# A change to a kernel

A Trainium2 kernel in Tile for eight cores. Each change is traced through the code before it is run; then its result is given, and at the end why.

## The inputs

From the reference program:

~~~python
D_MODEL = 1024
BATCH = 1
SEQ = 1024
DEPTH = 2
MEM_LEN = 256
N_EVEN = (DEPTH + 1) // 2
N_ODD = DEPTH // 2
EPS = 1e-6
A_HEADS = 4
A_WIDTH = D_MODEL // 2
HEAD_DIM = A_WIDTH // A_HEADS
IDX_HEADS = 16
IDX_DIM = 64
TOPK_MAX = 256
Q_BLOCK = 128
ROPE_THETA = 500000.0
POOL_WINDOWS = (2, 4, 8, 16)
B_WIDTH = D_MODEL - A_WIDTH
POOL_GROUP = B_WIDTH // len(POOL_WINDOWS)
AB_SIZES = (A_WIDTH, A_WIDTH, A_WIDTH, B_WIDTH, IDX_HEADS * IDX_DIM, IDX_HEADS, IDX_DIM)
IN_AB = sum(AB_SIZES)
AB_SPLITS = [int(s) for s in np.cumsum(AB_SIZES)[:-1]]
D_CONV = D_MODEL
CONV_WIDTH = 31
C_HEADS = 4
C_HEAD_DIM = D_MODEL // C_HEADS
D_FF = -(-8 * D_MODEL // (3 * 256)) * 256
kernel_name = 'hybrid_dsa_pool_conformer_trunk'
~~~

The reference program's inputs, by name, type and shape, before any split over the cores:

~~~text
x: bfloat16 [1, 1024, 1024]
mem: bfloat16 [1, 256, 1024]
norm_mix: bfloat16 [2, 1024]
norm_cross: bfloat16 [2, 1024]
norm_mem: bfloat16 [2, 1024]
norm_ffn: bfloat16 [2, 1024]
w_in_ab: bfloat16 [1, 1024, 3152]
a_q_norm: bfloat16 [1, 128]
a_k_norm: bfloat16 [1, 128]
pool_w: bfloat16 [1, 4, 128, 128]
pool_scale: bfloat16 [1, 512]
w_out_ab: bfloat16 [1, 1024, 1024]
conv_w_in: bfloat16 [1, 1024, 2048]
conv_b_in: bfloat16 [1, 2048]
conv_dw_w: bfloat16 [1, 31, 1024]
conv_dw_b: bfloat16 [1, 1024]
conv_ln_g: bfloat16 [1, 1024]
conv_ln_b: bfloat16 [1, 1024]
conv_w_out: bfloat16 [1, 1024, 1024]
cross_wq: bfloat16 [2, 1024, 1024]
cross_wk: bfloat16 [2, 1024, 1024]
cross_wv: bfloat16 [2, 1024, 1024]
cross_q_norm: bfloat16 [2, 256]
cross_k_norm: bfloat16 [2, 256]
cross_wo: bfloat16 [2, 1024, 1024]
ffn_w_gate: bfloat16 [2, 1024, 2816]
ffn_w_up: bfloat16 [2, 1024, 2816]
ffn_w_down: bfloat16 [2, 2816, 1024]
~~~

## The kernel

This version passes the check below.

~~~python
import numpy as np
import concourse.bass as bass
from concourse import mybir
F32 = mybir.dt.float32
BF = mybir.dt.bfloat16
H16 = mybir.dt.float16
AF = mybir.ActivationFunctionType
OP = mybir.AluOpType
AX = mybir.AxisListType
PSUM = bass.MemoryType.PSUM
NEG = -1.0e30
EPS = 1e-6
ROUNDS = 12
D0 = 0.5006
def input_shard_spec():
    c8 = ("core_b", "hbm")
    a8 = ("core_a", "core_b", "hbm")
    return {
        "x": (None, a8, None),
        "cross_wk": ("core_a", None, c8),
        "cross_wv": ("core_a", None, c8),
        "norm_mem": ("core_a", None),
        "cross_q_norm": ("core_a", None),
        "cross_k_norm": ("core_a", None),
        "conv_dw_w": (None, None, a8),
        "conv_dw_b": (None, a8),
        "ffn_w_gate": (None, None, a8),
        "ffn_w_up": (None, None, a8),
        "ffn_w_down": (None, a8, None),
    }
def _tables():
    t = np.arange(1024, dtype=np.float32)
    tab = np.zeros((1024, 128), np.float32)
    def cs(half):
        rot = 2 * half
        inv = (np.float32(500000.0) ** (-np.arange(half, dtype=np.float32) * np.float32(2.0) / np.float32(rot))).astype(np.float32)
        ang = (t[:, None] * inv[None, :]).astype(np.float32)
        return np.cos(ang.astype(np.float64)).astype(np.float32), np.sin(ang.astype(np.float64)).astype(np.float32)
    c, s = cs(16)
    tab[:, 0:16], tab[:, 16:32] = c, s
    c, s = cs(8)
    tab[:, 32:40], tab[:, 40:48] = c, s
    tab[:, 48] = t
    tab[:, 49] = np.where(t < 256, 2.0 ** -11, 3.0e38)
    tab[:, 50] = np.where(t < 128, 0.0, 1.0)
    tab[:, 51:59] = np.arange(8)[None, :]
    i = np.arange(16)
    for g in range(4):
        w = 2 ** (g + 1)
        for r in range(8):
            tab[r * 128:(r + 1) * 128, 64 + g * 16:80 + g * 16] = 1.0 / np.minimum(r * 128 + i + 1, w)
    return tab
def kernel(tc, ins, outs):
    nc = tc.nc
    out = outs[0]
    tab_d = nc.inline_tensor(_tables(), name="pos_tab")
    id_d = nc.inline_tensor(np.eye(128, dtype=np.float32), name="ident_tab")
    kidx_d = nc.inline_tensor(np.arange(1024).astype(np.float32)[None, :], name="kidx_tab")
    from contextlib import ExitStack
    es = ExitStack()
    with es:
        P = lambda name, bufs=1, **k: es.enter_context(tc.tile_pool(name=name, bufs=bufs, **k))
        con = P("con")
        wp = P("wp", 4)
        fwp = P("fw")
        wk2 = P("work", 2)
        sm = P("small", 3)
        per = P("per")
        gp = P("gp", 2)
        ps = P("ps", 3, space=PSUM)
        ps1 = P("ps1", 2, space=PSUM)
        def big(shape, dtype=F32):
            return ps.tile(shape, dtype, name="big", tag="big")
        def one(shape, dtype=F32):
            return ps1.tile(shape, dtype, name="one", tag="one")
        def xst(dtype=F32):
            return wk2.tile([128, 512], dtype, name="xs", tag="xs", bufs=3)
        def small(n, name):
            return sm.tile([128, n], F32, name=name, tag=name)
        x_bf = con.tile([128, 1024], BF, name="x_bf")
        for hf in range(2):
            nc.sync.dma_start(out=x_bf[:, hf * 512:(hf + 1) * 512], in_=ins["x"][0, :, hf * 512:(hf + 1) * 512])
        ident = con.tile([128, 128], F32, name="ident")
        nc.scalar.dma_start(out=ident[:], in_=id_d[:, :])
        def gain(name, l, eng=None):
            t = gp.tile([128, 1024], BF, name="gain", tag="gain")
            (eng or nc.gpsimd).dma_start(out=t[:], in_=ins[name][l, :].partition_broadcast(128))
            return t
        g_mix0 = gain("norm_mix", 0, nc.scalar)
        W = ins["w_in_ab"][0, :, :].rearrange("(k p) n -> p k n", p=128)
        wik = con.tile([128, 8, 80], BF, name="wik")
        nc.sync.dma_start(out=wik[:], in_=W[:, :, 3072:3152])
        pidg = nc.gpsimd.partition_id()
        pids = nc.sync.partition_id()
        pidv = nc.vector.partition_id()
        tab = con.tile([128, 128], F32, name="tab")
        nc.gpsimd.dma_start(out=tab[:], in_=tab_d[bass.ds(pidg * 128, 128), :])
        def rowb(name, ap, n, dtype=BF, eng=None):
            t = con.tile([128, n], dtype, name=name)
            (eng or nc.gpsimd).dma_start(out=t[:], in_=ap.partition_broadcast(128))
            return t
        gk = rowb("gk", ins["a_k_norm"][0, :], 128)
        gq = rowb("gq", ins["a_q_norm"][0, :], 128)
        id_h = con.tile([128, 128], H16, name="id_h")
        id_b = con.tile([128, 128], BF, name="id_b")
        ones_c = con.tile([128, 1], BF, name="ones_c")
        nc.vector.memset(ones_c[:], 1.0)
        mhalf = con.tile([128, 16], F32, name="mhalf")
        nc.vector.memset(mhalf[:], -0.5)
        colrows = con.tile([128, 128], BF, name="colrows")
        h = con.tile([128, 1024], F32, name="h")
        nc.vector.memset(h[:, 0:256], 0.0)
        warm = h[:, 0:256].bitcast(BF) if hasattr(h[:, 0:256], "bitcast") else None
        if warm is not None:
            wps = big([128, 512])
            for i in range(16):
                nc.tensor.matmul(wps[:], lhsT=warm[:, 0:128], rhs=warm[:], start=True, stop=True)
        ik_s = per.tile([128, 256], BF, name="ik_s")
        ik_a = per.tile([128, 8, 256], BF, name="ik_a")
        k_s = per.tile([128, 1024], BF, name="k_s")
        k_a = per.tile([128, 8, 1024], BF, name="k_a")
        v_s = per.tile([128, 512], H16, name="v_s")
        v_a = per.tile([128, 8, 512], H16, name="v_a")
        uh_s = per.tile([128, 64], H16, name="uh_s")
        uh_a = per.tile([128, 8, 64], H16, name="uh_a")
        xgB = per.tile([128, 8, 512], H16, name="xgB")
        yr = per.tile([128, 8, 128], H16, name="yr")
        mk_s = per.tile([128, 1024], BF, name="mk_s")
        mk_a = per.tile([128, 8, 1024], BF, name="mk_a")
        mv_s = per.tile([128, 512], H16, name="mv_s")
        mv_a = per.tile([128, 8, 512], H16, name="mv_a")
        GR = [list(range(8))]
        blk = {}
        def block(n, tiles):
            if "es" in blk:
                blk["es"].close()
            blk["es"] = es.enter_context(ExitStack())
            blk["cc"] = blk["es"].enter_context(tc.collective(replica_groups=GR, shared_outs=[t[:] for t in tiles], sems=n))
            blk["i"] = 0
        def sem():
            blk["i"] += 1
            return blk["cc"], blk["cc"].sems[blk["i"] - 1]
        block(6, (ik_a, k_a, v_a, uh_a, mk_a, mv_a))
        def gather(dst, src):
            cc, s = sem()
            inc = cc.remote_dma_broadcast_einops(dst, src, remote_sem=s, repeat="R p f -> S p R f")
            cc.wait_inc(s, inc, acquire=[dst])
        def a2a(dst, src):
            cc, s = sem()
            inc = cc.remote_dma_broadcast_einops(dst, src, remote_sem=s, rearrange="R P S F -> S P R F")
            cc.wait_inc(s, inc, acquire=[dst])
        def rsq(dst, src, mul, add):
            n = src.shape[1]
            t = sm.tile([128, 16], F32, name="rsq_t", tag="rsq_t")
            nc.vector.tensor_scalar(out=t[:, 0:n], in0=src, scalar1=mul, scalar2=add, op0=OP.mult, op1=OP.add)
            nc.gpsimd.tensor_tensor(out=dst, in0=t[:, 0:n], in1=mhalf[:, 0:n], op=OP.pow)
        def junk(n):
            t = wk2.tile([128, 1024], BF, name="junk", tag="junk", bufs=1)
            return t[:, 0:n]
        HALVES = ((0, 512), (512, 512))
        def row_rstd(src, parts=HALVES):
            ss = small(4, "ss")
            for i, (c0, f) in enumerate(parts):
                nc.scalar.activation(out=junk(f), in_=src[:, c0:c0 + f], func=AF.Square, scale=1.0 / 32.0, accum_out=ss[:, i:i + 1])
            t = small(1, "sst")
            nc.vector.tensor_scalar(out=t[:], in0=ss[:, 0:1], scalar1=ss[:, 1:2], scalar2=EPS, op0=OP.add, op1=OP.add)
            if len(parts) == 3:
                t2 = small(1, "sst2")
                nc.vector.tensor_scalar(out=t2[:], in0=t[:], scalar1=ss[:, 2:3], scalar2=None, op0=OP.add)
                t = t2
            r = small(1, "rstd")
            nc.gpsimd.tensor_tensor(out=r[:], in0=t[:], in1=mhalf[:, 0:1], op=OP.pow)
            return r
        def evac(psrc, outs_, sl):
            if "hi" in outs_:
                d = sl(outs_["hi"])
                nc.scalar.copy(out=d, in_=psrc)
                nc.vector.tensor_tensor(out=sl(outs_["lo"]), in0=psrc, in1=d, op=OP.subtract)
            if "h16" in outs_:
                nc.scalar.copy(out=sl(outs_["h16"]), in_=psrc)
        def norm_T(src, gain, outs_, col0=0, parts=HALVES):
            rstd = row_rstd(src, parts)
            for hf in range(2):
                xs = xst()
                nc.vector.scalar_tensor_tensor(out=xs[:], in0=src[:, hf * 512:(hf + 1) * 512], scalar=rstd[:],
                                               in1=gain[:, hf * 512:(hf + 1) * 512], op0=OP.mult, op1=OP.mult)
                pt = one([128, 4, 128])
                for c in range(4):
                    nc.tensor.transpose(pt[:, c, :], xs[:, c * 128:(c + 1) * 128], ident[:])
                evac(pt[:], outs_, lambda t: t[:, hf * 4:(hf + 1) * 4, col0:col0 + 128])
        xgq = [t[:].rearrange("p a b -> p (a b)")[:, q * 2048:(q + 1) * 2048].rearrange("p (r f) -> p r f", r=8) for t in (v_a, xgB) for q in range(2)]
        def norm_G(src, gain, parts=HALVES):
            rstd = row_rstd(src, parts)
            xs_ = wk2.tile([128, 1024], H16, name="p", tag="p")
            xg_ = wk2.tile([128, 8, 128], H16, name="pTs", tag="pTs")
            for hf in range(2):
                xs = xs_[:, hf * 512:(hf + 1) * 512]
                nc.vector.scalar_tensor_tensor(out=xs, in0=src[:, hf * 512:(hf + 1) * 512], scalar=rstd[:],
                                               in1=gain[:, hf * 512:(hf + 1) * 512], op0=OP.mult, op1=OP.mult)
                pt = one([128, 4, 128], H16)
                for c in range(4):
                    nc.tensor.transpose(pt[:, c, :], xs[:, c * 128:(c + 1) * 128], id_h[:])
                xg_s = xg_[:, hf * 4:(hf + 1) * 4, :]
                if hf == 0:
                    nc.scalar.copy(out=xg_s, in_=pt[:])
                else:
                    nc.vector.tensor_copy(out=xg_s, in_=pt[:])
                for q in range(2):
                    gather(xgq[hf * 2 + q], xg_s[:, q * 2:q * 2 + 2, :].rearrange("p a b -> p (a b)"))
        def wtile():
            return wp.tile([128, 4096], BF, name="w", tag="w")
        e0 = es.enter_context(ExitStack())
        L0 = e0.enter_context(tc.tile_pool(name="L0", bufs=1))
        acc = L0.tile([128, 1024], F32, name="acc")
        iqT = L0.tile([128, 16, 128], BF, name="iqT")
        qhi = L0.tile([128, 4, 128], BF, name="qhi")
        qlo = L0.tile([128, 4, 128], BF, name="qlo")
        abT = L0.tile([128, 8, 128], H16, name="abT")
        rsL = {n: L0.tile([128, 4], F32, name="rs_" + n) for n in "kq"}
        wts = L0.tile([128, 16], F32, name="wts")
        xhi = L0.tile([128, 8, 128], BF, name="xhi")
        xlo = L0.tile([128, 8, 128], BF, name="xlo")
        xe = xgB[:, 2:4, :].rearrange("p a (b c) -> p (a b) c", b=4)
        mb_ = L0.tile([128, 1024], F32, name="mb_")
        s16 = xgB[:, 4:6, :].rearrange("p a b -> p (a b)")
        j16 = xgB[:, 6:8, :].rearrange("p a b -> p (a b)")
        m16 = xgB[:, 0:2, :].rearrange("p a (b c) -> p (a b) c", b=4)
        poT = yr[:, 0:4, :]
        def f4(shape):
            return L0.tile(shape, F32, name="f4", tag="f4", bufs=3)
        def wcols(a, b, late=None):
            t = wtile()
            if late is not None:
                nc.vector.tensor_copy(out=t[:, 0:1], in_=late[:, 0:1])
            v = t[:].rearrange("p (k n) -> p k n", k=8)
            nc.sync.dma_start(out=v[:, :, 0:b - a], in_=W[:, :, a:b])
            return v
        norm_T(x_bf[:], g_mix0, {"hi": xhi, "lo": xlo})
        def proj(dst, wv, n):
            for si, s in enumerate([xhi, xlo]):
                for k in range(8):
                    nc.tensor.matmul(dst, lhsT=s[:, k, :], rhs=wv[:, k, 0:n], start=(si == 0 and k == 0), stop=(si == 1 and k == 7))
        def rope(x1, x2, half, c0, n, eng):
            cosv = tab[:, c0:c0 + half].unsqueeze(1).to_broadcast([128, n, half])
            sinv = tab[:, c0 + half:c0 + 2 * half].unsqueeze(1).to_broadcast([128, n, half])
            t1, t2, t3, t4 = [wk2.tile([128, n, half], F32, name="rt%d" % i, tag="rt%d" % i, bufs=1) for i in range(4)]
            eng.tensor_tensor(out=t1[:], in0=x1, in1=cosv, op=OP.mult)
            eng.tensor_tensor(out=t2[:], in0=x2, in1=sinv, op=OP.mult)
            eng.tensor_tensor(out=t3[:], in0=x2, in1=cosv, op=OP.mult)
            eng.tensor_tensor(out=t4[:], in0=x1, in1=sinv, op=OP.mult)
            eng.tensor_tensor(out=x1, in0=t1[:], in1=t2[:], op=OP.subtract)
            eng.tensor_tensor(out=x2, in0=t3[:], in1=t4[:], op=OP.add)
        pk = one([128, 80])
        proj(pk[:], wik, 80)
        nc.scalar.mul(out=wts[:], in_=pk[:, 0:16], mul=1.0 / 32.0)
        ikr = wk2.tile([128, 2, 64], F32, name="ikr", tag="ikr", bufs=1)
        nc.vector.tensor_copy(out=ikr[:, 0, :], in_=pk[:, 16:80])
        rope(ikr[:, 0:1, 0:8], ikr[:, 0:1, 8:16], 8, 32, 1, nc.vector)
        nc.vector.tensor_copy(out=ikr[:, 1, :], in_=ikr[:, 0, :])
        pt = one([128, 128])
        nc.tensor.transpose(pt[:], ikr[:].rearrange("p a b -> p (a b)"), ident[:])
        evac(pt[:], {"hi": ik_s, "lo": ik_s[:, 128:256]}, lambda t: t[:, 0:128])
        gather(ik_a[:], ik_s[:])
        def heads(w0, gain, normalize, dst_hi, dst_lo, name, late=None):
            wv = wcols(w0, w0 + 512, late)
            pp = one([128, 512])
            proj(pp[:], wv, 512)
            ssq = small(4, "ssq")
            for hh in range(4):
                nc.scalar.activation(out=junk(128), in_=pp[:, hh * 128:(hh + 1) * 128], func=AF.Square, accum_out=ssq[:, hh:hh + 1])
            rs = rsL[name]
            row = xst()[:].rearrange("p (a b) -> p a b", a=4)
            if normalize:
                rsq(rs[:], ssq[:], 1.0 / 128, EPS)
                for hh in range(4):
                    nc.vector.scalar_tensor_tensor(out=row[:, hh, :], in0=pp[:, hh * 128:(hh + 1) * 128], scalar=rs[:, hh:hh + 1],
                                                   in1=gain[:], op0=OP.mult, op1=OP.mult)
            else:
                rsq(rs[:], ssq[:], 1.0, 128 * EPS)
                nc.vector.tensor_tensor(out=row, in0=pp[:].rearrange("p (a b) -> p a b", a=4),
                                        in1=gain[:].unsqueeze(1).to_broadcast([128, 4, 128]), op=OP.mult)
            rope(row[:, :, 0:16], row[:, :, 16:32], 16, 0, 4, nc.vector)
            pt = one([128, 4, 128])
            for hh in range(4):
                nc.tensor.transpose(pt[:, hh, :], row[:, hh, :], ident[:])
            evac(pt[:], {"hi": dst_hi, "lo": dst_lo}, lambda t: t)
            return rs
        piq = big([128, 2, 512])
        for hf in range(2):
            iq2 = f4([128, 8, 2, 64])
            wv = wcols(2048 + hf * 512, 2560 + hf * 512)
            proj(piq[:, hf, :], wv, 512)
            pv = piq[:, hf, :].rearrange("p (a b) -> p a b", a=8)
            nc.scalar.copy(out=iq2[:, :, 0, :], in_=pv)
            nc.vector.tensor_copy(out=iq2[:, :, 1, :], in_=pv)
            v32 = iq2[:].rearrange("p a b c -> p (a b) c")
            rope(v32[:, :, 0:8], v32[:, :, 8:16], 8, 32, 16, nc.vector)
            for g in range(2):
                g8 = hf * 8 + g * 4
                pt = one([128, 4, 128])
                for c in range(4):
                    nc.tensor.transpose(pt[:, c, :], iq2[:, g * 4 + c, :, :].rearrange("p a b -> p (a b)"), ident[:])
                nc.scalar.copy(out=iqT[:, g8:g8 + 4, :], in_=pt[:])
                nc.vector.tensor_tensor(out=iqT[64:128, g8:g8 + 4, :], in0=pt[64:128, :, :], in1=iqT[64:128, g8:g8 + 4, :], op=OP.subtract)
        kidx = f4([128, 1024])
        nc.gpsimd.dma_start(out=kidx[:], in_=kidx_d[0, :].partition_broadcast(128))
        nc.vector.tensor_scalar(out=mb_[:], in0=kidx[:], scalar1=tab[:, 48:49], scalar2=NEG, op0=OP.is_gt, op1=OP.mult)
        mems = []
        fd0 = fwp.tile([128, 3, 1024], BF, name="fd", tag="fd")
        for mc in range(2):
            mb = fd0[:, mc, :]
            nc.vector.tensor_copy(out=mb[:, 0:1], in_=ik_s[:, 0:1])
            nc.sync.dma_start(out=mb, in_=ins["mem"][0, mc * 128:(mc + 1) * 128, :])
            mems.append(mb)
        g_mem = gp.tile([128, 1024], BF, name="gain", tag="gain")
        nc.vector.tensor_copy(out=g_mem[:, 0:1], in_=ik_s[:, 0:1])
        nc.sync.dma_start(out=g_mem[:], in_=ins["norm_mem"][0, :].partition_broadcast(128))
        nc.vector.tensor_scalar(out=colrows[:], in0=ik_s[:, 0:128], scalar1=3.0e38, scalar2=None, op0=OP.is_gt)
        nc.sync.dma_start(out=colrows[0:8, :], in_=ins["conv_ln_g"][0, :].rearrange("(c p) -> c p", p=128))
        nc.sync.dma_start(out=colrows[8:16, :], in_=ins["conv_ln_b"][0, :].rearrange("(c p) -> c p", p=128))
        nc.sync.dma_start(out=colrows[16:17, :], in_=ins["conv_b_in"][0:1, bass.ds(pids * 128, 128)])
        nc.sync.dma_start(out=colrows[17:18, :], in_=ins["conv_b_in"][0:1, bass.ds(pids * 128 + 1024, 128)])
        nc.sync.dma_start(out=colrows[18:19, :], in_=ins["conv_dw_b"][0:1, :])
        nc.sync.dma_start(out=colrows[19:23, :], in_=ins["pool_scale"][0, :].rearrange("(c p) -> c p", p=128))
        nc.sync.dma_start(out=colrows[32:63, :], in_=ins["conv_dw_w"][0, :, :])
        poolw = con.tile([128, 4, 128], BF, name="poolw")
        nc.sync.dma_start(out=poolw[:], in_=ins["pool_w"][0, :, :, :].rearrange("g c d -> c g d"))
        cgq = rowb("cgq", ins["cross_q_norm"][0, :], 256, eng=nc.sync)
        cgk = rowb("cgk", ins["cross_k_norm"][0, :], 256, eng=nc.sync)
        acc2 = f4([128, 1024])
        for hh in range(16):
            pb = big([128, 1024])
            for hf in range(2):
                for lo in range(2):
                    nc.tensor.matmul(pb[:, hf * 512:(hf + 1) * 512], lhsT=iqT[:, hh, :],
                                     rhs=ik_a[:, hf * 4:(hf + 1) * 4, lo * 128:(lo + 1) * 128], start=(lo == 0), stop=(lo == 1))
            r = wk2.tile([128, 1024], F32, name="rel", tag="rel", bufs=3)
            nc.scalar.activation(out=r[:], in_=pb[:], func=AF.Relu)
            if hh == 1:
                nc.gpsimd.tensor_scalar(out=acc2[:], in0=r[:], scalar1=wts[:, 1:2], scalar2=1.0, op0=OP.mult, op1=OP.mult)
            elif hh in (4, 7, 10):
                nc.gpsimd.tensor_scalar(out=r[:], in0=r[:], scalar1=wts[:, hh:hh + 1], scalar2=1.0, op0=OP.mult, op1=OP.mult)
                nc.gpsimd.tensor_tensor(out=acc2[:], in0=r[:], in1=acc2[:], op=OP.add)
            elif hh == 0:
                nc.vector.tensor_scalar(out=acc[:], in0=r[:], scalar1=wts[:, 0:1], scalar2=None, op0=OP.mult)
            elif hh < 15:
                nc.vector.scalar_tensor_tensor(out=acc[:], in0=r[:], scalar=wts[:, hh:hh + 1], in1=acc[:], op0=OP.mult, op1=OP.add)
            else:
                mn = small(1, "mn")
                nc.vector.scalar_tensor_tensor(out=acc[:], in0=r[:], scalar=wts[:, hh:hh + 1], in1=acc[:], op0=OP.mult, op1=OP.add)
                nc.vector.tensor_tensor_reduce(out=acc[:], in0=acc[:], in1=acc2[:], scale=1.0, scalar=3.0e38, op0=OP.add, op1=OP.min, accum_out=mn[:])
        mx = small(1, "mx")
        nc.vector.tensor_tensor_reduce(out=acc[:], in0=acc[:], in1=mb_[:], scale=1.0, scalar=-3.0e38, op0=OP.add, op1=OP.max, accum_out=mx[:])
        rng = small(1, "rng")
        nc.vector.tensor_scalar(out=rng[:], in0=mx[:], scalar1=mn[:], scalar2=1.0e-20, op0=OP.subtract, op1=OP.max)
        inv = small(1, "inv")
        nc.vector.reciprocal(out=inv[:], in_=rng[:])
        mni = small(1, "mni")
        nc.vector.scalar_tensor_tensor(out=mni[:], in0=mn[:], scalar=-1.0, in1=inv[:], op0=OP.mult, op1=OP.mult)
        nbi = small(1, "nbi")
        nc.vector.tensor_scalar(out=nbi[:], in0=mni[:], scalar1=2.0 ** -10, scalar2=None, op0=OP.add)
        nc.scalar.activation(out=s16, in_=acc[:], func=AF.Relu, scale=inv[:], bias=nbi[:])
        sN = f4([128, 1024])
        nc.scalar.activation(out=sN[:], in_=acc[:], func=AF.Relu, scale=inv[:], bias=nbi[:])
        tcur = None
        for i in range(ROUNDS):
            cnt = small(1, "cnt")
            nc.vector.tensor_scalar(out=j16, in0=s16, scalar1=(D0 if i == 0 else tcur[:]), scalar2=0.0, op0=OP.is_ge, op1=OP.add, accum_out=cnt[:])
            d = D0 * 2.0 ** -i
            pr = small(1, "pr")
            nc.vector.tensor_scalar(out=pr[:], in0=cnt[:], scalar1=255.5, scalar2=d, op0=OP.is_ge, op1=OP.mult)
            tn = small(1, "tn")
            if i == 0:
                nc.vector.tensor_scalar(out=tn[:], in0=pr[:], scalar1=D0 - d / 2, scalar2=None, op0=OP.add)
            else:
                nc.vector.scalar_tensor_tensor(out=tn[:], in0=pr[:], scalar=-d / 2, in1=tcur[:], op0=OP.add, op1=OP.add)
            tcur = tn
        hi_t = small(1, "hi_t")
        nc.vector.tensor_scalar(out=hi_t[:], in0=tcur[:], scalar1=D0 * 2.0 ** -(ROUNDS - 1) * 0.51, scalar2=None, op0=OP.add)
        chi = small(1, "chi")
        nc.vector.tensor_scalar(out=j16, in0=s16, scalar1=hi_t[:], scalar2=0.0, op0=OP.is_ge, op1=OP.add, accum_out=chi[:])
        yc = wk2.tile([128, 1024], F32, name="rel", tag="rel", bufs=3)
        nc.vector.scalar_tensor_tensor(out=yc[:], in0=s16, scalar=hi_t[:], in1=sN[:], op0=OP.is_lt, op1=OP.mult)
        m8 = small(8, "m8")
        nc.vector.max(out=m8[:], in_=yc[:])
        ix = small(1, "ix")
        nc.vector.tensor_scalar(out=ix[:], in0=chi[:], scalar1=-1.0, scalar2=255.0, op0=OP.mult, op1=OP.add)
        ix2 = small(1, "ix2")
        nc.vector.tensor_scalar(out=ix2[:], in0=ix[:], scalar1=7.0, scalar2=0.0, op0=OP.min, op1=OP.max)
        m8b = small(8, "m8b")
        tau = small(1, "tau")
        nc.vector.scalar_tensor_tensor(out=m8b[:], in0=tab[:, 51:59], scalar=ix2[:], in1=m8[:], op0=OP.is_equal, op1=OP.mult, accum_out=tau[:])
        tau2 = small(1, "tau2")
        nc.vector.tensor_scalar(out=tau2[:], in0=tau[:], scalar1=tab[:, 49:50], scalar2=2.0 ** -11, op0=OP.min, op1=OP.max)
        nc.vector.tensor_scalar(out=mb_[:], in0=sN[:], scalar1=tau2[:], scalar2=NEG, op0=OP.is_lt, op1=OP.mult)
        heads(512, gk, True, k_s[:, 0:512].rearrange("p (a b) -> p a b", a=4), k_s[:, 512:1024].rearrange("p (a b) -> p a b", a=4), "k")
        gather(k_a[:], k_s[:])
        rq = heads(0, gq, False, qhi[:], qlo[:], "q", late=ik_s)
        nc.gpsimd.tensor_tensor(out=xe, in0=xhi[:], in1=xlo[:], op=OP.add)
        nc.scalar.copy(out=id_h[:], in_=ident[:])
        nc.scalar.copy(out=id_b[:], in_=ident[:])
        nc.scalar.copy(out=h[:], in_=x_bf[:])
        wv = wcols(1024, 1536)
        pp = one([128, 512])
        for k in range(8):
            nc.tensor.matmul(pp[:], lhsT=xe[:, k, :], rhs=wv[:, k, :], start=(k == 0), stop=(k == 7))
        nc.scalar.copy(out=v_s[:], in_=pp[:])
        gather(v_a[:], v_s[:])
        wv = wcols(1536, 2048)
        pu = one([128, 4, 128])
        for g in range(4):
            for k in range(8):
                nc.tensor.matmul(pu[:, g, :], lhsT=wv[:, k, g * 128:(g + 1) * 128], rhs=xe[:, k, :], start=(k == 0), stop=(k == 7))
        U = f4([128, 4, 144])
        nc.scalar.copy(out=U[:, :, 16:144], in_=pu[:])
        nc.gpsimd.tensor_copy(out=uh_s[:].rearrange("p (g t) -> p g t", g=4), in_=U[:, :, 128:144])
        gather(uh_a[:], uh_s[:])
        wkv = wtile()
        wkvv = wkv[:].rearrange("p (a k n) -> p a k n", a=2, k=8)
        nc.sync.dma_start(out=wkvv[:, 0, :, :], in_=ins["cross_wk"][0, :, :].rearrange("(k p) n -> p k n", p=128))
        nc.sync.dma_start(out=wkvv[:, 1, :, :], in_=ins["cross_wv"][0, :, :].rearrange("(k p) n -> p k n", p=128))
        gkq = L0.tile([128, 256], F32, name="gkq")
        nc.gpsimd.tensor_tensor(out=gkq[:], in0=cgq[:], in1=cgk[:], op=OP.mult)
        kTh = mk_s[:, 0:512].rearrange("p (d m) -> p d m", d=2)
        kTl = mk_s[:, 512:1024].rearrange("p (d m) -> p d m", d=2)
        for mc in range(2):
            mb = mems[mc]
            mhi = L0.tile([128, 8, 128], BF, name="mhi", tag="mhi")
            mlo = L0.tile([128, 8, 128], BF, name="mlo", tag="mlo")
            norm_T(mb, g_mem, {"hi": mhi, "lo": mlo, "h16": m16})
            pk = one([128, 256])
            for si, s in enumerate([mhi, mlo]):
                for k in range(8):
                    nc.tensor.matmul(pk[:], lhsT=s[:, k, :], rhs=wkvv[:, 0, k, :], start=(si == 0 and k == 0), stop=(si == 1 and k == 7))
            ssm = small(1, "ssm")
            nc.scalar.activation(out=junk(256), in_=pk[:], func=AF.Square, accum_out=ssm[:])
            rk = small(1, "rk")
            rsq(rk[:], ssm[:], 1.0 / 256, EPS)
            kk = xst()
            nc.vector.scalar_tensor_tensor(out=kk[:, 0:256], in0=pk[:], scalar=rk[:], in1=gkq[:], op0=OP.mult, op1=OP.mult)
            pt = one([128, 2, 128])
            for d in range(2):
                nc.tensor.transpose(pt[:, d, :], kk[:, d * 128:(d + 1) * 128], ident[:])
            evac(pt[:], {"hi": kTh, "lo": kTl}, lambda t: t[:, :, mc * 128:(mc + 1) * 128])
            pv = one([128, 256])
            for k in range(8):
                nc.tensor.matmul(pv[:], lhsT=m16[:, k, :], rhs=wkvv[:, 1, k, :], start=(k == 0), stop=(k == 7))
            nc.scalar.copy(out=mv_s[:, mc * 256:(mc + 1) * 256], in_=pv[:])
        gather(mk_a[:], mk_s[:])
        gather(mv_a[:], mv_s[:])
        nc.vector.tensor_scalar(out=U[:, :, 0:16], in0=uh_a[:, bass.ds((pidv + 7) % 8, 1), :].rearrange("p a (g t) -> p (a g) t", g=4),
                                scalar1=tab[:, 50:51], scalar2=None, op0=OP.mult)
        S1 = f4([128, 4, 144])
        S2 = f4([128, 4, 144])
        pe = nc.gpsimd
        pe.tensor_tensor(out=S1[:, :, 1:144], in0=U[:, :, 1:144], in1=U[:, :, 0:143], op=OP.add)
        pe.tensor_tensor(out=S2[:, 1:4, 3:144], in0=S1[:, 1:4, 3:144], in1=S1[:, 1:4, 1:142], op=OP.add)
        pe.tensor_tensor(out=S1[:, 2:4, 7:144], in0=S2[:, 2:4, 7:144], in1=S2[:, 2:4, 3:140], op=OP.add)
        pe.tensor_tensor(out=S2[:, 3:4, 15:144], in0=S1[:, 3:4, 15:144], in1=S1[:, 3:4, 7:136], op=OP.add)
        for g, S in enumerate([S1, S2, S1, S2]):
            pe.tensor_tensor(out=S[:, g, 16:32], in0=S[:, g, 16:32], in1=tab[:, 64 + g * 16:80 + g * 16], op=OP.mult)
            pe.tensor_scalar(out=S[:, g, 32:144], in0=S[:, g, 32:144], scalar1=1.0 / 2 ** (g + 1), scalar2=1.0, op0=OP.mult, op1=OP.mult)
            pe.tensor_tensor(out=poT[:, g, :], in0=S[:, g, 16:144], in1=U[:, g, 16:144], op=OP.subtract)
        colp = one([128, 128], BF)
        nc.tensor.transpose(colp[:], colrows[:], id_b[:])
        cols = con.tile([128, 128], F32, name="cols")
        nc.scalar.copy(out=cols[:], in_=colp[:])
        py = one([128, 4, 128])
        for g in range(4):
            nc.tensor.matmul(py[:, g, :], lhsT=poolw[:, g, :], rhs=poT[:, g, :], start=True, stop=True)
        for g in range(4):
            nc.scalar.activation(out=abT[:, 4 + g, :], in_=py[:, g, :], func=AF.Copy, scale=cols[:, 19 + g:20 + g])
        def logits(hh):
            pb = big([128, 1024])
            for hf in range(2):
                trip = [(qhi, 0), (qlo, 0), (qhi, 512)]
                for i, (qq, o) in enumerate(trip):
                    nc.tensor.matmul(pb[:, hf * 512:(hf + 1) * 512], lhsT=qq[:, hh, :],
                                     rhs=k_a[:, hf * 4:(hf + 1) * 4, o + hh * 128:o + (hh + 1) * 128], start=(i == 0), stop=(i == 2))
            return pb
        def softmax(hh, pb):
            lm = wk2.tile([128, 1024], F32, name="rel", tag="rel", bufs=3)
            mxh = small(1, "mxh")
            nc.vector.tensor_tensor_reduce(out=lm[:], in0=pb[:], in1=mb_[:], scale=1.0, scalar=-3.0e38, op0=OP.add, op1=OP.max, accum_out=mxh[:])
            nb = small(1, "nb")
            nc.vector.scalar_tensor_tensor(out=nb[:], in0=mxh[:], scalar=-1.0, in1=rq[:, hh:hh + 1], op0=OP.mult, op1=OP.mult)
            p = wk2.tile([128, 1024], H16, name="p", tag="p")
            s = small(1, "s")
            nc.scalar.activation(out=p[:], in_=lm[:], func=AF.Exp, bias=nb[:], scale=rq[:, hh:hh + 1], accum_out=s[:])
            return p, s
        def weighted(hh, p, s):
            ri = small(1, "ri")
            nc.vector.reciprocal(out=ri[:], in_=s[:])
            dg = wk2.tile([128, 128], H16, name="dg", tag="dg")
            nc.vector.tensor_scalar(out=dg[:], in0=id_h[:], scalar1=ri[:], scalar2=None, op0=OP.mult)
            pTs = wk2.tile([128, 8, 128], H16, name="pTs", tag="pTs")
            for b in range(2):
                pT = one([128, 4, 128])
                for c in range(4):
                    nc.tensor.matmul(pT[:, c, :], lhsT=p[:, (b * 4 + c) * 128:(b * 4 + c + 1) * 128], rhs=dg[:], start=True, stop=True)
                if b == 0:
                    nc.scalar.copy(out=pTs[:, 0:4, :], in_=pT[:])
                else:
                    nc.vector.tensor_copy(out=pTs[:, 4:8, :], in_=pT[:])
            pa = one([128, 128])
            for c in range(8):
                nc.tensor.matmul(pa[:], lhsT=v_a[:, c, hh * 128:(hh + 1) * 128], rhs=pTs[:, c, :], start=(c == 0), stop=(c == 7))
            nc.scalar.copy(out=abT[:, hh, :], in_=pa[:])
            return s
        pbs = [logits(hh) for hh in range(3)]
        sm_ = [softmax(0, pbs[0])]
        for hh in range(4):
            if hh == 0:
                pbs.append(logits(3))
            if hh < 3:
                sm_.append(softmax(hh + 1, pbs[hh + 1]))
            s = weighted(hh, *sm_[hh])
        def out_proj(srcT, wdram, korder=tuple(range(8)), split=0):
            acc_ = big([128, 1024])
            wr = wdram.rearrange("(k p) n -> p k n", p=128)
            wts_ = []
            for q in range(2):
                wt = wtile()
                wv_ = wt[:].rearrange("p (k n) -> p k n", k=4)
                nc.sync.dma_start(out=wv_, in_=wr[:, q * 4:(q + 1) * 4, :])
                wts_.append(wv_)
            order = [(nh, k) for k in korder[:split] for nh in range(2)] + [(nh, k) for nh in range(2) for k in korder[split:]]
            first, last = korder[0], korder[-1]
            for nh, k in order:
                nc.tensor.matmul(acc_[:, nh * 512:(nh + 1) * 512], lhsT=srcT[:, k, :], rhs=wts_[k // 4][:, k % 4, nh * 512:(nh + 1) * 512],
                                 start=(k == first), stop=(k == last))
            for nh in range(2):
                nc.vector.tensor_tensor(out=h[:, nh * 512:(nh + 1) * 512], in0=acc_[:, nh * 512:(nh + 1) * 512], in1=h[:, nh * 512:(nh + 1) * 512], op=OP.add)
        block(22, (k_a, v_a, xgB, yr, mk_a))
        out_proj(abT, ins["w_out_ab"][0, :, :], korder=(4, 5, 6, 7, 0, 1, 2, 3), split=7)
        e0.close()
        late = s
        act = P("act", reuse_waits="tile")
        xT = act.tile([128, 8, 128], H16, name="xT")
        hiT = act.tile([128, 8, 128], BF, name="hiT")
        loT = act.tile([128, 8, 128], BF, name="loT")
        hd = act.tile([128, 3, 1024], BF, name="hd")
        qTh = hd[:, 0, :].rearrange("p (a b) -> p a b", a=8)
        qTl = hd[:, 1, :].rearrange("p (a b) -> p a b", a=8)
        dgw = act.tile([128, 31, 128], H16, name="dgw")
        id_2 = act.tile([128, 128], H16, name="id_2")
        z = act.tile([128, 1056], H16, name="z")
        cvT = xT
        PIECES = [(0, 512), (512, 384), (896, 128)]
        sos = [act.tile([128, 8, f], BF, name="so%d" % i) for i, (_, f) in enumerate(PIECES)]
        k_f = k_a[:].rearrange("p a b -> p (a b)")
        mk_f = mk_a[:].rearrange("p a b -> p (a b)")
        def piece(flat, c0, f):
            return flat[:, c0 * 8:(c0 + f) * 8].rearrange("p (r f) -> p r f", r=8)
        nc.vector.memset(z[:, 0:30], 0.0)
        def cross(l):
            norm_T(h[:], gain("norm_cross", l), {"hi": hiT, "lo": loT})
            pq = big([128, 8, 128])
            wr = ins["cross_wq"][l, :, :].rearrange("(k p) n -> p k n", p=128)
            wts_ = []
            for q in range(2):
                wt = wtile()
                wv_ = wt[:].rearrange("p (k n) -> p k n", k=4)
                nc.sync.dma_start(out=wv_, in_=wr[:, q * 4:(q + 1) * 4, :])
                wts_.append(wv_)
            sq = wk2.tile([128, 8, 128], BF, name="junk", tag="junk", bufs=1)
            pss = one([128, 4])
            rs = small(4, "rsx")
            pl = big([128, 4, 256])
            def logits2(b):
                for hh in range(b * 2, b * 2 + 2):
                    for d in range(2):
                        nc.tensor.matmul(pss[:, hh:hh + 1], lhsT=sq[:, hh * 2 + d, :], rhs=ones_c[:], start=(d == 0), stop=(d == 1))
                hs = slice(b * 2, b * 2 + 2)
                rsq(rs[:, hs], pss[:, hs], 1.0, 256 * EPS)
                for hh in range(b * 2, b * 2 + 2):
                    ops = [(d, qq, o) for d in range(2) for qq, o in ((qTh, 0), (qTl, 0), (qTh, 512))]
                    for i, (d, qq, o) in enumerate(ops):
                        nc.tensor.matmul(pl[:, hh, :], lhsT=qq[:, hh * 2 + d, :], rhs=mk_a[:, l * 4 + hh, o + d * 256:o + (d + 1) * 256], start=(i == 0), stop=(i == 5))
            for c in range(8):
                for k in range(8):
                    for si, s in enumerate([hiT, loT]):
                        nc.tensor.matmul(pq[:, c, :], lhsT=wts_[k // 4][:, k % 4, c * 128:(c + 1) * 128], rhs=s[:, k, :],
                                         start=(k == 0 and si == 0), stop=(k == 7 and si == 1))
                if c % 4 == 3:
                    sl = slice(c - 3, c + 1)
                    nc.scalar.copy(out=qTh[:, sl, :], in_=pq[:, sl, :])
                    nc.vector.tensor_tensor(out=qTl[:, sl, :], in0=pq[:, sl, :], in1=qTh[:, sl, :], op=OP.subtract)
                    nc.scalar.activation(out=sq[:, sl, :], in_=pq[:, sl, :], func=AF.Square)
                if c == 5:
                    logits2(0)
            logits2(1)
            mxx = small(4, "mxx")
            nb = small(4, "nbx")
            p = wk2.tile([128, 4, 256], H16, name="p", tag="p")
            s = small(4, "sx")
            ri = small(4, "rix")
            pT = big([128, 8, 128])
            pTs = wk2.tile([128, 8, 128], H16, name="pTs", tag="pTs")
            po = big([128, 8, 128])
            for b in range(2):
                hs = slice(b * 2, b * 2 + 2)
                nc.vector.tensor_reduce(out=mxx[:, hs], in_=pl[:, hs, :], axis=AX.X, op=OP.max)
                nc.vector.scalar_tensor_tensor(out=nb[:, hs], in0=mxx[:, hs], scalar=-1.0, in1=rs[:, hs], op0=OP.mult, op1=OP.mult)
                for hh in range(b * 2, b * 2 + 2):
                    nc.scalar.activation(out=p[:, hh, :], in_=pl[:, hh, :], func=AF.Exp, bias=nb[:, hh:hh + 1], scale=rs[:, hh:hh + 1], accum_out=s[:, hh:hh + 1])
                nc.vector.reciprocal(out=ri[:, hs], in_=s[:, hs])
                for hh in range(b * 2, b * 2 + 2):
                    dg = wk2.tile([128, 128], H16, name="dg", tag="dg")
                    nc.vector.tensor_scalar(out=dg[:], in0=id_h[:], scalar1=ri[:, hh:hh + 1], scalar2=None, op0=OP.mult)
                    for m in range(2):
                        nc.tensor.matmul(pT[:, hh * 2 + m, :], lhsT=p[:, hh, m * 128:(m + 1) * 128], rhs=dg[:], start=True, stop=True)
                bs = slice(b * 4, b * 4 + 4)
                nc.scalar.copy(out=pTs[:, bs, :], in_=pT[:, bs, :])
                for hh in range(b * 2, b * 2 + 2):
                    for d in range(2):
                        for m in range(2):
                            nc.tensor.matmul(po[:, hh * 2 + d, :], lhsT=mv_a[:, l * 4 + hh, m * 256 + d * 128:m * 256 + (d + 1) * 128], rhs=pTs[:, hh * 2 + m, :], start=(m == 0), stop=(m == 1))
                nc.vector.tensor_copy(out=xT[:, bs, :], in_=po[:, bs, :])
            out_proj(xT, ins["cross_wo"][l, :, :], split=4)
        def xg(k, t):
            return xgq[k // 2][:, t * 4:(t + 1) * 4, (k % 2) * 128:(k % 2 + 1) * 128]
        def ffn(l):
            fg = fwp.tile([128, 8, 352], BF, name="fg", tag="fg")
            fu = fwp.tile([128, 8, 352], BF, name="fu", tag="fu")
            fd = fd0 if l == 0 else fwp.tile([128, 3, 1024], BF, name="fd", tag="fd")
            if l == 0:
                for t in (fg, fu, fd):
                    nc.vector.tensor_copy(out=t[:, 0, 0:1], in_=late[:])
            nc.sync.dma_start(out=fg[:], in_=ins["ffn_w_gate"][l, :, :].rearrange("(k p) n -> p k n", p=128))
            nc.sync.dma_start(out=fu[:], in_=ins["ffn_w_up"][l, :, :].rearrange("(k p) n -> p k n", p=128))
            nc.sync.dma_start(out=fd[:, 0:2, :], in_=ins["ffn_w_down"][l, 0:256, :].rearrange("(f p) n -> p f n", p=128))
            nc.sync.dma_start(out=fd[0:96, 2, :], in_=ins["ffn_w_down"][l, 256:352, :])
            norm_G(h[:], gain("norm_ffn", l))
            for c in range(3):
                m = 128 if c < 2 else 96
                pgs = [big([128, 2, 512]) for _ in range(2)]
                for kh in range(2):
                    for t in range(2):
                        for gi, wt in enumerate((fg, fu)):
                            for k in range(kh * 4, kh * 4 + 4):
                                nc.tensor.matmul(pgs[t][0:m, gi, :], lhsT=wt[:, k, c * 128:c * 128 + m], rhs=xg(k, t), start=(k == 0), stop=(k == 7))
                for t in range(2):
                    sg = xst()
                    nc.scalar.activation(out=sg[0:m, :], in_=pgs[t][0:m, 0, :], func=AF.Silu)
                    nc.vector.tensor_tensor(out=hd[0:m, c, t * 512:(t + 1) * 512], in0=pgs[t][0:m, 1, :], in1=sg[0:m, :], op=OP.mult)
                    if l == 0 and c == 0 and t == 0:
                        gate_ = small(1, "gate")
                        nc.vector.tensor_scalar(out=gate_[:], in0=sg[:, 0:1], scalar1=3.0e38, scalar2=None, op0=OP.is_gt)
                        nc.vector.tensor_scalar(out=id_2[:], in0=id_h[:], scalar1=gate_[:], scalar2=None, op0=OP.add)
                        for j in range(31):
                            (nc.gpsimd if j % 3 == 0 else nc.vector).tensor_scalar(out=dgw[:, j, :], in0=id_2[:], scalar1=cols[:, 32 + j:33 + j], scalar2=1.0, op0=OP.mult, op1=OP.mult)
            tl = small(1, "tl")
            nc.scalar.activation(out=tl[0:96, :], in_=sg[0:96, 0:1], func=AF.Square)
            def down(i):
                c0, f = PIECES[i]
                so = sos[i]
                for r2 in range(4):
                    pd = big([128, 2, 512])
                    for a in range(2):
                        for c in range(3):
                            m = 128 if c < 2 else 96
                            nc.tensor.matmul(pd[:, a, 0:f], lhsT=hd[0:m, c, (r2 * 2 + a) * 128:(r2 * 2 + a + 1) * 128], rhs=fd[0:m, c, c0:c0 + f],
                                             start=(c == 0), stop=(c == 2))
                    if r2 % 2 == 0:
                        nc.scalar.copy(out=so[:, r2 * 2:r2 * 2 + 2, :], in_=pd[:, :, 0:f])
                    else:
                        nc.vector.tensor_copy(out=so[:, r2 * 2:r2 * 2 + 2, :], in_=pd[:, :, 0:f])
                a2a(piece(k_f, c0, f), so[:])
            def reduce(i):
                c0, f = PIECES[i]
                rv = piece(k_f, c0, f)
                pr = one([128, 512])
                for r in range(8):
                    nc.tensor.matmul(pr[:, 0:f], lhsT=id_b[:], rhs=rv[:, r, :], start=(r == 0), stop=(r == 7))
                if l == 0:
                    nc.vector.tensor_tensor(out=h[:, c0:c0 + f], in0=pr[:, 0:f], in1=h[:, c0:c0 + f], op=OP.add)
                else:
                    o_s = hiT[:].rearrange("p a b -> p (a b)")[:, c0:c0 + f]
                    nc.vector.tensor_tensor(out=o_s, in0=pr[:, 0:f], in1=h[:, c0:c0 + f], op=OP.add)
                    o_a = piece(mk_f, c0, f)
                    gather(o_a, o_s)
                    nc.sync.dma_start(out=out[0, :, c0:c0 + f].rearrange("(r p) f -> p r f", r=8), in_=o_a)
            down(0)
            down(1)
            reduce(0)
            down(2)
            reduce(1)
            reduce(2)
        cross(0)
        ffn(0)
        wc_r = ins["conv_w_in"][0, :, :].rearrange("(k p) n -> p k n", p=128)
        cwin = wtile()[:, 0:2048].rearrange("p (k a n) -> p k a n", k=8, a=2)
        for i in range(2):
            nc.sync.dma_start(out=cwin[:, :, i, :], in_=wc_r[:, :, bass.ds(pids * 128 + i * 1024, 128)])
        norm_G(h[:], gain("norm_mix", 1), PIECES)
        pgs = [big([128, 2, 512]) for _ in range(2)]
        for kh in range(2):
            for t in range(2):
                for gi in (1, 0):
                    for k in range(kh * 4, kh * 4 + 4):
                        nc.tensor.matmul(pgs[t][:, gi, :], lhsT=cwin[:, k, gi, :], rhs=xg(k, t), start=(k == 0), stop=(k == 7))
        for t in range(2):
            sg = xst()
            nc.scalar.activation(out=sg[:], in_=pgs[t][:, 1, :], func=AF.Sigmoid, bias=cols[:, 17:18])
            nc.vector.scalar_tensor_tensor(out=z[:, 30 + t * 512:30 + (t + 1) * 512], in0=pgs[t][:, 0, :], scalar=cols[:, 16:17], in1=sg[:], op0=OP.add, op1=OP.mult)
        py = big([128, 2, 512])
        ys = wk2.tile([128, 8, 128], H16, name="pTs", tag="pTs")
        for t in range(2):
            for j in range(31):
                nc.tensor.matmul(py[:, t, :], lhsT=dgw[:, j, :], rhs=z[:, t * 512 + j:t * 512 + j + 512], start=(j == 0), stop=(j == 30))
            nc.vector.tensor_scalar(out=ys[:, t * 4:(t + 1) * 4, :].rearrange("p a b -> p (a b)"), in0=py[:, t, :], scalar1=cols[:, 18:19], scalar2=None, op0=OP.add)
        a2a(yr[:], ys[:])
        pt16 = one([128, 1024], H16)
        for c in range(8):
            nc.tensor.transpose(pt16[:, c * 128:(c + 1) * 128], yr[:, c, :], id_h[:])
        st = act.tile([128, 2, 6], F32, name="st")
        yt = wk2.tile([128, 1024], F32, name="rel", tag="rel", bufs=3)
        for i in range(2):
            nc.scalar.copy(out=yt[:, i * 512:(i + 1) * 512], in_=pt16[:, i * 512:(i + 1) * 512])
            nc.vector.bn_stats(out=st[:, i, :], in_=yt[:, i * 512:(i + 1) * 512])
        mv = act.tile([128, 2], F32, name="mv")
        nc.vector.bn_aggr(out=mv[:], in_=st[:])
        rl = small(1, "rl")
        rsq(rl[:], mv[:, 1:2], 1.0, EPS)
        xs = wk2.tile([128, 1024], H16, name="p", tag="p")
        pt2 = one([128, 8, 128], H16)
        for hf in range(2):
            nc.vector.tensor_scalar(out=xs[:, hf * 512:(hf + 1) * 512], in0=yt[:, hf * 512:(hf + 1) * 512], scalar1=mv[:, 0:1], scalar2=rl[:], op0=OP.subtract, op1=OP.mult)
            for c in range(hf * 4, hf * 4 + 4):
                nc.tensor.transpose(pt2[:, c, :], xs[:, c * 128:(c + 1) * 128], id_h[:])
            for c in range(hf * 4, hf * 4 + 4):
                nc.scalar.activation(out=cvT[:, c, :], in_=pt2[:, c, :], func=AF.Silu, scale=cols[:, c:c + 1], bias=cols[:, 8 + c:9 + c])
        out_proj(cvT, ins["conv_w_out"][0, :, :])
        cross(1)
        ffn(1)
~~~

## The check

Each version is built for the chip and then run in the instruction-level simulator with its race detector on. The run must end, and the outputs must be finite and agree with the reference within bounds. A version can fail by a data race, a semaphore race, a deadlock, NaN or inf, wrong values, a read of memory that it has not written, or a refusal by the build. The simulator fills memory that was never written with NaN and refuses most reads of bytes that still belong to an earlier tile. Tile gives a tile its slot at its first write; tiles of one tag take their slots in the order in which the code first writes them, while other ready work may be reordered; a deadlock over slots is found when the kernel is built. The race detector takes semaphore waits and drains, with what follows from them, as order. Queue order serves between TensorE's matmuls and transposes, except in the row-tile case below; on another engine it does not order a compute instruction's write after an earlier compute instruction's read, whatever the distance. It also counts as data races, when nothing orders them, two engines on one PSUM bank and 32-partition quadrant, reads included; two matmuls from different row tiles of one tiling mode into one bank and quadrant; and two Pool instructions in which different Q7 cores both read or both write the same 16 partitions, the cores being counted from each operand's start partition. A wait on an engine's compute instruction covers its earlier compute instructions. Most reads of SBUF or PSUM bytes last written under another tensor's name are refused, padding included.

## Change 1, to the kernel above

~~~diff
--- before.py
+++ after.py
@@ -178,12 +178,16 @@
                 nc.vector.tensor_tensor(out=sl(outs_["lo"]), in0=psrc, in1=d, op=OP.subtract)
             if "h16" in outs_:
                 nc.scalar.copy(out=sl(outs_["h16"]), in_=psrc)
-        def norm_T(src, gain, outs_, col0=0, parts=HALVES):
+        def norm_T(src, gain, outs_, col0=0, parts=HALVES, side=False):
             rstd = row_rstd(src, parts)
             for hf in range(2):
                 xs = xst()
-                nc.vector.scalar_tensor_tensor(out=xs[:], in0=src[:, hf * 512:(hf + 1) * 512], scalar=rstd[:],
-                                               in1=gain[:, hf * 512:(hf + 1) * 512], op0=OP.mult, op1=OP.mult)
+                if side:
+                    nc.scalar.activation(out=xs[:], in_=src[:, hf * 512:(hf + 1) * 512], func=AF.Copy, scale=rstd[:])
+                    nc.gpsimd.tensor_tensor(out=xs[:], in0=xs[:], in1=gain[:, hf * 512:(hf + 1) * 512], op=OP.mult)
+                else:
+                    nc.vector.scalar_tensor_tensor(out=xs[:], in0=src[:, hf * 512:(hf + 1) * 512], scalar=rstd[:],
+                                                   in1=gain[:, hf * 512:(hf + 1) * 512], op0=OP.mult, op1=OP.mult)
                 pt = one([128, 4, 128])
                 for c in range(4):
                     nc.tensor.transpose(pt[:, c, :], xs[:, c * 128:(c + 1) * 128], ident[:])
@@ -240,10 +244,10 @@
             for si, s in enumerate([xhi, xlo]):
                 for k in range(8):
                     nc.tensor.matmul(dst, lhsT=s[:, k, :], rhs=wv[:, k, 0:n], start=(si == 0 and k == 0), stop=(si == 1 and k == 7))
-        def rope(x1, x2, half, c0, n, eng):
+        def rope(x1, x2, half, c0, n, eng, tg="rt"):
             cosv = tab[:, c0:c0 + half].unsqueeze(1).to_broadcast([128, n, half])
             sinv = tab[:, c0 + half:c0 + 2 * half].unsqueeze(1).to_broadcast([128, n, half])
-            t1, t2, t3, t4 = [wk2.tile([128, n, half], F32, name="rt%d" % i, tag="rt%d" % i, bufs=1) for i in range(4)]
+            t1, t2, t3, t4 = [wk2.tile([128, n, half], F32, name="%s%d" % (tg, i), tag="%s%d" % (tg, i), bufs=1) for i in range(4)]
             eng.tensor_tensor(out=t1[:], in0=x1, in1=cosv, op=OP.mult)
             eng.tensor_tensor(out=t2[:], in0=x2, in1=sinv, op=OP.mult)
             eng.tensor_tensor(out=t3[:], in0=x2, in1=cosv, op=OP.mult)
@@ -273,13 +277,12 @@
             if normalize:
                 rsq(rs[:], ssq[:], 1.0 / 128, EPS)
                 for hh in range(4):
-                    nc.vector.scalar_tensor_tensor(out=row[:, hh, :], in0=pp[:, hh * 128:(hh + 1) * 128], scalar=rs[:, hh:hh + 1],
-                                                   in1=gain[:], op0=OP.mult, op1=OP.mult)
+                    nc.scalar.activation(out=row[:, hh, :], in_=pp[:, hh * 128:(hh + 1) * 128], func=AF.Copy, scale=rs[:, hh:hh + 1])
             else:
                 rsq(rs[:], ssq[:], 1.0, 128 * EPS)
-                nc.vector.tensor_tensor(out=row, in0=pp[:].rearrange("p (a b) -> p a b", a=4),
-                                        in1=gain[:].unsqueeze(1).to_broadcast([128, 4, 128]), op=OP.mult)
-            rope(row[:, :, 0:16], row[:, :, 16:32], 16, 0, 4, nc.vector)
+                nc.scalar.copy(out=row, in_=pp[:].rearrange("p (a b) -> p a b", a=4))
+            nc.gpsimd.tensor_tensor(out=row, in0=row, in1=gain[:].unsqueeze(1).to_broadcast([128, 4, 128]), op=OP.mult)
+            rope(row[:, :, 0:16], row[:, :, 16:32], 16, 0, 4, nc.gpsimd, "pt")
             pt = one([128, 4, 128])
             for hh in range(4):
                 nc.tensor.transpose(pt[:, hh, :], row[:, hh, :], ident[:])
@@ -393,9 +396,6 @@
         tau2 = small(1, "tau2")
         nc.vector.tensor_scalar(out=tau2[:], in0=tau[:], scalar1=tab[:, 49:50], scalar2=2.0 ** -11, op0=OP.min, op1=OP.max)
         nc.vector.tensor_scalar(out=mb_[:], in0=sN[:], scalar1=tau2[:], scalar2=NEG, op0=OP.is_lt, op1=OP.mult)
-        heads(512, gk, True, k_s[:, 0:512].rearrange("p (a b) -> p a b", a=4), k_s[:, 512:1024].rearrange("p (a b) -> p a b", a=4), "k")
-        gather(k_a[:], k_s[:])
-        rq = heads(0, gq, False, qhi[:], qlo[:], "q", late=ik_s)
         nc.gpsimd.tensor_tensor(out=xe, in0=xhi[:], in1=xlo[:], op=OP.add)
         nc.scalar.copy(out=id_h[:], in_=ident[:])
         nc.scalar.copy(out=id_b[:], in_=ident[:])
@@ -406,15 +406,18 @@
             nc.tensor.matmul(pp[:], lhsT=xe[:, k, :], rhs=wv[:, k, :], start=(k == 0), stop=(k == 7))
         nc.scalar.copy(out=v_s[:], in_=pp[:])
         gather(v_a[:], v_s[:])
-        wv = wcols(1536, 2048)
+        wv = wcols(1536, 2048, ik_s)
         pu = one([128, 4, 128])
         for g in range(4):
             for k in range(8):
                 nc.tensor.matmul(pu[:, g, :], lhsT=wv[:, k, g * 128:(g + 1) * 128], rhs=xe[:, k, :], start=(k == 0), stop=(k == 7))
         U = f4([128, 4, 144])
         nc.scalar.copy(out=U[:, :, 16:144], in_=pu[:])
-        nc.gpsimd.tensor_copy(out=uh_s[:].rearrange("p (g t) -> p g t", g=4), in_=U[:, :, 128:144])
+        nc.scalar.copy(out=uh_s[:].rearrange("p (g t) -> p g t", g=4), in_=pu[:, :, 112:128])
         gather(uh_a[:], uh_s[:])
+        heads(512, gk, True, k_s[:, 0:512].rearrange("p (a b) -> p a b", a=4), k_s[:, 512:1024].rearrange("p (a b) -> p a b", a=4), "k")
+        gather(k_a[:], k_s[:])
+        rq = heads(0, gq, False, qhi[:], qlo[:], "q")
         wkv = wtile()
         wkvv = wkv[:].rearrange("p (a k n) -> p a k n", a=2, k=8)
         nc.sync.dma_start(out=wkvv[:, 0, :, :], in_=ins["cross_wk"][0, :, :].rearrange("(k p) n -> p k n", p=128))
@@ -427,7 +430,7 @@
             mb = mems[mc]
             mhi = L0.tile([128, 8, 128], BF, name="mhi", tag="mhi")
             mlo = L0.tile([128, 8, 128], BF, name="mlo", tag="mlo")
-            norm_T(mb, g_mem, {"hi": mhi, "lo": mlo, "h16": m16})
+            norm_T(mb, g_mem, {"hi": mhi, "lo": mlo, "h16": m16}, side=True)
             pk = one([128, 256])
             for si, s in enumerate([mhi, mlo]):
                 for k in range(8):
@@ -437,7 +440,8 @@
             rk = small(1, "rk")
             rsq(rk[:], ssm[:], 1.0 / 256, EPS)
             kk = xst()
-            nc.vector.scalar_tensor_tensor(out=kk[:, 0:256], in0=pk[:], scalar=rk[:], in1=gkq[:], op0=OP.mult, op1=OP.mult)
+            nc.scalar.activation(out=kk[:, 0:256], in_=pk[:], func=AF.Copy, scale=rk[:])
+            nc.gpsimd.tensor_tensor(out=kk[:, 0:256], in0=kk[:, 0:256], in1=gkq[:], op=OP.mult)
             pt = one([128, 2, 128])
             for d in range(2):
                 nc.tensor.transpose(pt[:, d, :], kk[:, d * 128:(d + 1) * 128], ident[:])
~~~

### Trace

1. Hunks in order.
 - `norm_T` gains `side`. When it is true, `xs` (tag "xs", 3 slots) is written by ScalarE and then multiplied in place by Pool.
 - `rope` gains `tg`. Tags become "%s%d", so "pt0" to "pt3" can exist beside "rt0" to "rt3" in `wk2`, `bufs=1`.
 - `heads`: the `pp` (PSUM) reads move to ScalarE. Gain and rope run on Pool with tag "pt".
 - The two `heads` calls and `gather(k_a[:], k_s[:])` move below `gather(uh_a[:], uh_s[:])`. `late=ik_s` moves from the q weights to the 1536 weights.
 - `uh_s` is read from `pu[:, :, 112:128]` on ScalarE.
 - The memory `norm_T` passes `side=True`. `kk` is made by ScalarE, then Pool.

2. Operand legality. Does Pool touch PSUM? The new Pool lines are `in0=xs[:]` with `gain`, `in0=row` with the broadcast gain, the rope operands in `row`, `tab` and "pt", and `kk` with `gkq`. All are SBUF. The PSUM sources `pp`, `pk` and `pu` are read by `nc.scalar`, which the Trainium skill allows. `func=AF.Copy, scale=rs[:, hh:hh + 1]` gives a [128,1] pointer scale, which ScalarE accepts. Closed.

3. Values.
 - `norm_T`: src·rstd·gain is now two F32 steps instead of one fused step. `xs` is F32, so at most last-bit rounding could differ.
 - k: pp·rs, then ·gk over all four heads. q: copy, then ·gq, with rs deferred to `rq` as before.
 - `uh_s`: `U[:, :, 16:144]` holds pu, so U column 128 is pu column 112 and column 143 is pu column 127. The slice `112:128` is the same 16 columns, rounded once to fp16.
 - Values close.

4. Weight slots, tag "w", 4 slots.
 - Order was 2048, 2560, 512, 0 (late), 1024, 1536, wkv. It is now 2048, 2560, 1024, 1536 (late), 512, 0, wkv.
 - Slots are s0, s1, s2, s3, s0, s1, s2. The 512 load waits for the last matmul on 2048, which is in `piq` hf=0. The 0 load waits for 2560. The wkv load waits for the v matmuls. None of those readers waits on a later weight tile.
 - The late write `t[:, 0:1]` is overwritten by the DMA of all 8×512 columns, and `ik_s` is written much earlier. No cycle.

5. Tag "one" (2 PSUM slots).
 - Order is pp(v), pu, pp(k), pt(k), pp(q), pt(q), and then the memory tiles. pp(k) needs pp(v) released, which `v_s` does. pt(k) needs pu released, which the two scalar copies do.
 - The U copy needs an f4 slot. That sequence is iq2, iq2, kidx, acc2, sN, U, S1, S2, unchanged, so U takes kidx's slot, freed at the first `mb_` write. S1 takes acc2's and S2 takes sN's.
 - No cycle. Both pu reads are on ScalarE, so there is no second reading engine on the bank.

6. Semaphores. `sem()` hands out `sems[0..5]` in call order. Before: ik, k, v, uh, mk, mv. Now: ik, v, uh, k, mk, mv. Six calls, six semaphores, one wait each, the same on every core. `v_a` is not used before its gather within this block, and it is listed in `shared_outs`. Closed.

7. Pool neighbours. In-place multiplies and rope follow one another on Pool. The skill says Pool instructions are no barrier between Q7 cores, but all operands here start at partition 0, so core k meets only its own 16 partitions, and Tile supplies the dependency waits. ScalarE to Pool on `xs`, `row` and `kk`, and Pool to TensorE for the transposes, are tile dependencies. Closed.

8. xgB regions. m16 is rows 0:2, xe 2:4, s16 4:6, j16 6:8. The move changes none of these, and xe is still written before both of its users. Closed.

9. Space. The new "pt" tags are [128,4,16] F32 = 256 B each, so 1024 B. The rt tags stay at 512 B because of n=16, half=8. Does 1 KiB fit? Bytes per partition, tiles padded to 32 B:
 - con: 2048+512+1280+512+4·256+32+64+256+4096+1024+512+512+512 = 12384.
 - wp: 4·8192 = 32768. fw: 5632+5632+6144 = 17408. gp: 4096.
 - work: xs 6144, junk 2048, rt 2048, ikr 512, rel 12288, p 4096, pTs 4096, dg 512 = 31744; with pt 32768.
 - small: 36 tags at 32 B and rsq_t at 64 B, 1216·3 = 3648.
 - per: 512+4096+2048+16384+1024+8192+128+1024+8192+2048+2048+16384+1024+8192 = 71296.
 - Together: 173344 before, 174368 after.

10. The two pools that take turns on top of that.
 - L0: 4096+4096+1024+1024+2048+64+64+4096 (xhi, xlo)+4096 (mb_)+12288+1024+4096 (mhi, mlo) = 38016. After: 212384.
 - act: xT, hiT, loT 6144, hd 6144, dgw 7936, id_2 256, z 2112, sos 16384, st 64, mv 32 = 39072. After: 213440. Before: 212416.

11. The limit. The Trainium skill's SBUF page gives 224 KiB active less 16 KiB of DMA scratch, i.e. 229376−16384 = 212992. The old kernel fits with 576 B left. The new one fits during L0 with 608 B left, but at `act = P("act", reuse_waits="tile")` it needs 448 B too much. `wk2` stays open to the end, so the "pt" bytes are still reserved then.

12. How firm is that? It rests on the 32 B padding. Without padding, small falls to 1044 B and the total is near 210.8 KB, which fits. With padding, the passing version lies just inside the bound, so the constants do not contradict it.

13. Weighing. Order, slots, semaphores, operands and values all close. The only fault found is the four new one-buffer tags, which push the act phase 448 B past 212992. That would stop the build before any run. The forecast is a refusal for lack of space. The doubt lies in the allocator's padding.

Verdict before the run: the build refuses it (chance of passing: 40 in 100).

### Result

The version was refused by the build.

~~~text
ValueError: Not enough space for pool "act" with 38.15625 kb per partition, max_allocated=0 in MemoryType.SB. There was 37.5625 kb per partition left
Pool allocated at kernel.py:72
~~~

## Trying a fix

Steps 9 to 11 found it: "act" asks 38.15625 kb, step 10's 39072 B, with 37.5625 kb (38464 B) left. The shortage is 608 B, not 448. The 1024 B of `"pt"` must go; the `"rt"` slots, four of 512 B, hold these 256 B tiles.

~~~diff
--- before.py
+++ after.py
@@ -283,5 +283,5 @@
                 nc.scalar.copy(out=row, in_=pp[:].rearrange("p (a b) -> p a b", a=4))
             nc.gpsimd.tensor_tensor(out=row, in0=row, in1=gain[:].unsqueeze(1).to_broadcast([128, 4, 128]), op=OP.mult)
-            rope(row[:, :, 0:16], row[:, :, 16:32], 16, 0, 4, nc.gpsimd, "pt")
+            rope(row[:, :, 0:16], row[:, :, 16:32], 16, 0, 4, nc.gpsimd)
             pt = one([128, 4, 128])
             for hh in range(4):
~~~

`work` returns to its passing size, so "act" finds 39488 B for its 39072 B, with 416 B spare. The rope of `heads` stays on Pool and now takes the slots that the VectorE ropes of `ikr` and `iq2` held. Those come earlier in the code and need nothing from `heads`, so no slot cycle arises. What remains is the risk of a fault in the reordered calls that the refusal hid; operands, semaphores and values appear sound. Chance of passing: 86 in 100.

The patched version passed the check.

The run confirms that the `act` pool fits and that the moved `heads` calls pass; it was not run on a chip. "must go" is too strong: 608 B freed elsewhere would do. The patch cures the fault, keeping the rope on Pool. It gives up the separate slots, so the ropes of `heads` wait for the VectorE ropes to release theirs. Another place, untested, is `L0.tile` for the rope temporaries, which are unused after `e0.close()`.

## Why change 1 failed

The rule comes from the message: when a pool is placed, its padded tiles must fit in the SBUF left per partition by the pools still open.

`wk2` stays open to the end, so a temporary that only `rope` uses still counts against `act`, after `e0.close()`. Before the change these lines were protected by sharing: `heads` used the "rt" tags, sized by the larger tiles of `iq2`, at no extra space. `act` then fitted with 416 B spare.

On a chip. The build refuses this version, so no program exists and nothing reaches a chip.

The trace in hindsight. The forecast was right, and steps 9 to 11 decided it.

The margins are false by 160 B, bytes the printed tiles do not account for. Step 11, "576 B left": 416. Step 11, "with 608 B left" for `L0`: 448. Steps 11 and 13, "448 B" and its repeat: 608. Step 9's tile sums recount correctly.

Step 12's doubt about padding is settled: 39072 B arises only with `st` and `mv` padded to 64 and 32 B. The limit of 212992 B held to within 160 B. The patched version passed with the order, semaphores, operands and values that steps 2 to 8 argued for, though with the rope temporaries in shared slots.

To carry over. When a change adds bytes to a pool that stays open while later pools are placed, add up, with 32 B padding, all that is open at each of those pools. In a kernel this full, 1 KiB of temporaries decides the build, and an estimate can miss, here by 160 B.
